# A change to a kernel

A Trainium2 kernel in raw Bass. Each change is traced through the code before it is run; then its result is given, and at the end why.

## The inputs

From the reference program:

~~~python
D_MODEL = 1024
BATCH = 1
SEQ = 1024
DEPTH = 1
N_MEM = 256
Q_BLOCK = 128
RMS_EPS = 1e-6
NEG_INF = -1e30
ROPE_THETA = 10000.0
POS_OFFSET_MAX = 1024
DIFF_HEADS = 8
DIFF_HALF_DIM = 32
DIFF_V_DIM = 2 * DIFF_HALF_DIM
DIFF_QK_WIDTH = DIFF_HEADS * 2 * DIFF_HALF_DIM
DIFF_WIDTH = DIFF_HEADS * DIFF_V_DIM
MLA_HEADS = 8
MLA_Q_RANK = 256
MLA_KV_RANK = 128
MLA_NOPE_DIM = 64
MLA_ROPE_DIM = 32
MLA_QK_DIM = MLA_NOPE_DIM + MLA_ROPE_DIM
MLA_V_DIM = 64
MLA_WIDTH = MLA_HEADS * MLA_V_DIM
MIX_WIDTH = DIFF_WIDTH + MLA_WIDTH
IN_SPLITS = (DIFF_QK_WIDTH,
             2 * DIFF_QK_WIDTH,
             2 * DIFF_QK_WIDTH + DIFF_WIDTH,
             2 * DIFF_QK_WIDTH + DIFF_WIDTH + MLA_Q_RANK,
             2 * DIFF_QK_WIDTH + DIFF_WIDTH + MLA_Q_RANK + MLA_KV_RANK)
IN_PROJ_WIDTH = IN_SPLITS[-1] + MLA_ROPE_DIM
MEM_HEADS = 4
MEM_HEAD_DIM = 128
MEM_WIDTH = MEM_HEADS * MEM_HEAD_DIM
N_GROUPS = 4
EXPERTS_PER_GROUP = 8
N_EXPERTS = N_GROUPS * EXPERTS_PER_GROUP
def setup_inputs(seed=0):
    out = dict(first_inputs(seed))
    for name, value in second_inputs(seed + 1).items():
        if name != "x":
            out[name + "_2"] = value
    return out
def setup_inputs(seed=0):
    import zlib
    import numpy as np
    out = dict(_drawn_inputs(seed))
    spreads = {}
    factors = {'diff_lambda_k2': 7.369,
     'norm_cross_g': 5.804,
     'norm_mem_g': 4.333,
     'b_group_router': 11.488,
     'b_expert_router': 3.342,
     'fox_q_gain_2': 7.179,
     'fox_k_gain_2': 8.0,
     'mlstm_i_bias_2': 200.0,
     'mlstm_h_gain_2': 4.057,
     'swa_q_gain_2': 8.0,
     'swa_k_gain_2': 8.0,
     'swa_sinks_2': 200.0,
     'rel_bias_2': 3.206}
    for name, (base, spread) in spreads.items():
        noise = np.random.default_rng([zlib.crc32(name.encode()), seed]).standard_normal(out[name].shape)
        drawn = base * np.exp(spread * noise) if base else spread * noise
        out[name] = jnp.asarray(drawn.astype(out[name].dtype))
    for name, factor in factors.items():
        out[name] = (out[name] * factor).astype(out[name].dtype)
    return out
~~~

## The kernel

This version passes the check below. Parts that the changes do not touch are left out, as marked.

~~~python
from contextlib import ExitStack
import numpy as np
import concourse.bass as bass
from concourse import mybir
F32 = mybir.dt.float32
F32R = mybir.dt.float32r
I32 = mybir.dt.int32
U32 = mybir.dt.uint32
ALU = mybir.AluOpType
ACT = mybir.ActivationFunctionType
AX = mybir.AxisListType.X
P = 128
S = 1024
D = 1024
ST = S // P
KD = D // P
HALF = 512
# ... lines 18 to 22 left out
MLA_HEADS, MLA_QR, MLA_KVR, NOPE, ROPE, MLA_V = 8, 256, 128, 64, 32, 64
# ... lines 24 to 29 left out
MEM_T, MEM_HEADS, MEM_HD = 256, 4, 128
MEM_W = MEM_HEADS * MEM_HD
GROUPS, PER_GROUP = 4, 8
EXPERTS = GROUPS * PER_GROUP
FF = 256
BLK = 128
N_SPARE = 2 * S // (BLK + 1)
N_BLOCKS = EXPERTS + N_SPARE
SEQUENCE = [0] + [b for n in range(N_SPARE) for b in (2 * n + 1, 2 * n + 2, EXPERTS + n)] + list(range(2 * N_SPARE + 1, EXPERTS))
RAW, RAW_DOWN = 6, 3
NO_TOKEN = 65536.0
ROUNDING = 1.5 * 2.0 ** 23
HD = 64
C_FQ, C_FF, C_CU, C_MQ, C_MI, C_MO, C_SQ = 0, 768, 772, 1540, 2308, 2316, 2572
C_FV, C_MV, C_SV, C_GATES = 512, 2052, 3212, 3340
# ... lines 45 to 51 stand in the diff
GAIN_ROWS = {}
_row = 0
for _name, _count in (("norm_mix_g", 8), ("norm_cross_g", 8), ("norm_mem_g", 8), ("norm_ffn_g", 8),
                      ("attn_norm_2", 8), ("ffn_norm_2", 8), ("mla_out_g", 4), ("mla_q_norm_g", 2),
                      ("mla_kv_norm_g", 1), ("mlstm_h_gain_2", 2), ("conv_w_2", 6)):
    GAIN_ROWS[_name] = (_row, _count)
    _row += _count
for _name in ("diff_out_g", "fox_q_gain_2", "fox_k_gain_2", "swa_q_gain_2", "swa_k_gain_2"):
    GAIN_ROWS[_name] = (_row, 1)
    _row += 1
N_GAINS = _row
SEMS = 32
class Chain:
    def __init__(self, sem):
        self.sem, self.total, self.start, self.count = sem, 0, 0, 0
    def enter(self, i, per):
        self.start, self.count, self.per = self.total + i * per, 0, per
    def leave(self, rounds):
        assert self.count == self.per, (self.count, self.per)
        self.total += rounds * self.per
        self.start, self.count = self.total, 0
# ... lines 73 to 75 left out
    def settle(self):
        self.total += self.count
        self.start, self.count = self.total, 0
class Core:
    def __init__(self, nc, ctx, dram, out, scratch):
        self.nc, self.ctx, self.dram, self.out = nc, ctx, dram, out
        self.scratch = scratch
# ... lines 83 to 85 left out
        self.bank, self.taken = 0, 0
# ... lines 87 to 96 left out
        self.odd_rows_kept = ctx.enter_context(nc.semaphore("odd_rows_kept"))
        self.row_weights_in = [ctx.enter_context(nc.semaphore(f"row_weights_in{b}")) for b in range(2)]
        self.expert_highs = ctx.enter_context(nc.semaphore("expert_up_highs"))
        self.expert_lows = ctx.enter_context(nc.semaphore("expert_up_lows"))
        self.up_weights_in = ctx.enter_context(nc.semaphore("up_weights_in"))
        self.raw_in = [ctx.enter_context(nc.semaphore(f"expert_weights_in{s}")) for s in range(RAW + RAW_DOWN)]
        self.X = sb("X", [P, ST, D])
# ... lines 104 to 113 left out
    def unused(self, name):
        self.names[name] = self.names.get(name, 0) + 1
# ... lines 116 to 121 left out
        self.bank, self.taken = 1 - self.bank, 0
# ... lines 123 to 125 left out
    def sems(self, phase, names):
        n = len(names.split())
        got = self.banks[self.bank][self.taken:self.taken + n]
        assert len(got) == n, phase
        self.taken += n
        return got
# ... lines 132 to 134 left out
    def own(self, engine_name, engine):
        chain = self.chains[engine_name]
        def link(ins):
            value = chain.step()
            ins.then_inc(chain.sem, 1)
            engine.wait_ge(chain.sem, value)
# ... lines 141 to 149 left out
def part(x, *index):
    return tuple(t[index] for t in x) if isinstance(x, tuple) else x[index]
# ... lines 152 to 179 left out
    steps(0, per_round, before=False, own=True)
# ... lines 181 to 183 left out
    steps(rounds, max(lag for lag, _ in stages), before=True, own=False)
def setup(k):
    nc = k.nc
    with k.phase() as ctx:
        rows = k.sb("gain_rows", [N_GAINS, P], ctx=ctx)
        turned = k.ps("turned", [P, N_GAINS], ctx)
        x_in, gains_in, ident_made, gains_turned = k.sems("setup", "x_in gains_in ident_made gains_turned")
        block = ctx.enter_context(nc.Block())
# ... lines 192 to 194 left out
        def _(sp):
            for name, (row, count) in GAIN_ROWS.items():
                if name in doubled:
                    for half in range(2):
# ... lines 199 to 205 left out
        def _(act):
            x = k.dram["x"].rearrange("a (t p) d -> p (a t) d", p=P)
            with act.Fori(0, ST) as t:
                act.dma_start(k.X[:, bass.ds(t, 1), :], x[:, bass.ds(t, 1), :]).then_inc(x_in, 16)
            act.wait_ge(x_in, 16 * ST)
        @block.gpsimd
        def _(pool):
            link = k.own("pool", pool)
            link(nc.gpsimd.memset(k.ident[:], 0.0))
            nc.gpsimd.affine_select(out=k.ident[:], in_=k.ident[:], compare_op=ALU.not_equal, fill=1.0,
                                    base=0, pattern=[[-1, P]], channel_multiplier=1).then_inc(ident_made, 1)
            link(nc.gpsimd.memset(k.ones64[:], 0.0))
            link(nc.gpsimd.memset(k.ones[:], 1.0))
        @block.vector
        def _(dve):
            link = k.own("dve", dve)
            dve.wait_ge(k.chains["pool"].sem, 3)
            link(nc.vector.memset(k.ones64[0:64, 0:64], 1.0))
            link(nc.vector.memset(k.ones64[64:128, 64:128], 1.0))
            dve.wait_ge(gains_turned, 1)
            link(nc.vector.tensor_copy(k.gains[:], turned[:, :]))
        @block.tensor
        def _(pe):
            pe.wait_ge(ident_made, 1)
            pe.wait_ge(gains_in, 16 * n_loads)
            nc.tensor.transpose(turned[:, :], rows[:, :], k.ident[0:N_GAINS, 0:N_GAINS]).then_inc(gains_turned, 1)
        for e in ("dve", "pool"):
            k.chains[e].settle()
def norm_turn(k, phase, X, tiles, gain, HT, rows_out=None, rows_gain=None, save=None):
    nc = k.nc
    pairs = tiles // 2
    with k.phase() as ctx:
# ... lines 238 to 246 left out
        even_squares, odd_squares, mean_ready, root_ready, rstd_ready, scaled_ready, turns, stored, kept0, kept1, highs, lows0, lows1, passed = k.sems(
            phase, "even_squares odd_squares mean_ready root_ready rstd_ready scaled_ready turns stored kept0 kept1 highs lows0 lows1 passed")
        kept, lows = (kept0, kept1), (lows0, lows1)
        block = ctx.enter_context(nc.Block())
# ... lines 251 to 305 left out
            def _(pool):
                pool.sem_inc(lows1, 1)
                with pool.Fori(0, pairs) as i:
                    pool.wait_ge(highs, 2 * i + 2)
                    pool.sem_inc(passed, 1)
                    cols = bass.ds((2 * i + 1) * P, P)
                    nc.gpsimd.tensor_tensor(HT[1][:, :, cols], plain[1][:, :, :], HT[0][:, :, cols],
                                            ALU.subtract).then_inc(lows1, 1)
        if save is not None:
            @block.sync
            def _(sp):
                sp.dma_start(save, X[:, :, :]).then_inc(kept0, 16)
                sp.wait_ge(kept0, 16 + 16)
# ... lines 319 to 332 left out
            def _(sp):
                sp.dma_start(row_gain[:], rows_gain.broadcast_to([P, D])).then_inc(row_gain_in, 16)
                with sp.Fori(0, pairs) as i:
                    for b in range(2):
                        sp.wait_ge(rows_made, 2 * i + b + 1 + 2)
                        sp.dma_start(rows_out[bass.ds((2 * i + b) * P, P), :], gained[b][:]).then_inc(kept[b], 16)
                sp.wait_ge(kept0, 16 * pairs + 16)
                sp.wait_ge(kept1, 16 * pairs + 16)
# ... lines 341 to 353 left out
def project_rows(k, phase, w, n_chunks, src, kc, dest, scale=1.0, gain=None, tokens=S, low=None, column_scale=None):
    nc = k.nc
    to_dram = not isinstance(dest, tuple)
    with k.phase() as ctx:
# ... lines 358 to 362 left out
        acc = [k.ps(f"{phase}_acc{b}", [P, max(tokens, HALF)], ctx) for b in range(2)]
        if gain is not None:
            square = k.sb(f"{phase}_square", [P, S], ctx=ctx)
            norm = k.sb(f"{phase}_norm", [P, S], ctx=ctx)
            sums = k.ps(f"{phase}_sums", [P, S], ctx)
            squared, summed, meaned, rooted = k.sems(phase, "squared summed meaned rooted")
        w_in0, w_in1, products, split, passed, evacuated, stored0, stored1, highs = k.sems(
            phase, "w_in0 w_in1 products split passed evacuated stored0 stored1 highs")
        stores = 1 if low is None else 2
        w_in, stored = (w_in0, w_in1), (stored0, stored1)
        block = ctx.enter_context(nc.Block())
        pairs, tail = n_chunks // 2, n_chunks % 2
        w_view = w.rearrange("(c p) n -> p c n", p=P)
        def chunks(engine, body, start=0):
# ... lines 377 to 383 left out
        def _(sp):
            def load(j, b, r):
                if paired:
                    sp.wait_ge(split, 2 * j + 2)
                else:
                    sp.wait_ge(products, j + 1)
                sp.dma_start(raw[b][:, :, :], w_view[:, :, bass.ds(j * P, P)]).then_inc(w_in[b], 16)
            chunks(sp, load)
        if paired:
            @block.gpsimd
            def _(pool):
                pool.sem_inc(split, 4)
                pool.wait_ge(split, 4 + 4)
                chunks(pool, lambda j, b, r: split_weights(nc, pool, j, b, (w_in[b], 16 * r + 16), raw, weights, products,
                                                           split, passed), start=1)
        @block.tensor
        def _(pe):
# ... lines 401 to 403 left out
            def multiply(j, b, r, sum_last):
                pe.wait_ge(*((split, 2 * j + 2 + 4) if paired else (w_in[b], 16 * r + 16)))
                pe.wait_ge(evacuated, j + 1)
                for c in range(kc):
                    if c == 2 and sum_last:
                        sum_squares(j - 1)
                    for at in range(0, tokens, HALF):
                        to = min(at + HALF, tokens)
# ... lines 412 to 466 left out
            def _(dve):
                split_first(nc, dve, w_in, raw, weights, split)
                def low_part(j, b, r):
                    dve.wait_ge(highs, j + 1)
                    dve.wait_ge(stored[b], 32 * r + 16)
                    nc.vector.scalar_tensor_tensor(out=low_stage[b][:], in0=acc[b][:, 0:tokens],
                                                   scalar=column_scale[:, bass.ds(j, 1)], in1=stage[b][:], op0=ALU.mult, op1=ALU.subtract).then_inc(evacuated, 1)
                chunks(dve, low_part)
        if paired and low is None and gain is None:
            @block.vector
            def _(dve):
                split_first(nc, dve, w_in, raw, weights, split)
# ... lines 479 to 493 left out
def project_tokens(k, phase, loads, n_cols, src, kc, dest, tiles=ST):
    nc = k.nc
    pieces = [(c, min(HALF, n_cols - c)) for c in range(0, n_cols, HALF)]
    with k.phase() as ctx:
        weights = k.sb(f"{phase}_w", [P, kc, n_cols], ctx=ctx)
        tokens = [k.sb(f"{phase}_tokens{b}", [P, kc, P], ctx=ctx) for b in range(2)]
        acc = [k.ps(f"{phase}_acc{b}", [P, 2 * HALF], ctx) for b in range(2)]
        w_in, copied, products, evacuated, passed = k.sems(phase, "w_in copied products evacuated passed")
        block = ctx.enter_context(nc.Block())
        @block.sync
        def _(sp):
            for view, col, n in loads:
                into = weights[:, :, col:col + n]
                if kc == 1:
                    into = into.rearrange("p c (h n) -> p (c h) n", n=view.shape[-1])
                sp.dma_start(into, view).then_inc(w_in, 16)
        if isinstance(src, tuple):
            @block.gpsimd
            def _(pool):
                with pool.Fori(0, tiles // 2) as i:
                    for b in range(2):
                        pool.wait_ge(products, i * 2 + b + 1)
                        pool.sem_inc(passed, 1)
                        high, low = (x[:, 0:kc, bass.ds((i * 2 + b) * P, P)] for x in src)
                        nc.gpsimd.tensor_tensor(tokens[b][:, :, :], high, low, ALU.add).then_inc(copied, 1)
        else:
            @block.scalar
            def _(act):
                with act.Fori(0, tiles // 2) as i:
                    for b in range(2):
                        act.wait_ge(products, i * 2 + b + 1)
                        nc.scalar.activation(tokens[b][:, :, :], src[:, 0:kc, bass.ds((i * 2 + b) * P, P)],
                                             ACT.Copy).then_inc(copied, 1)
# ... lines 527 to 540 left out
        def _(dve):
            dve.sem_inc(evacuated, 2)
            with dve.Fori(0, tiles // 2) as i:
                for b in range(2):
                    dve.wait_ge(products, i * 2 + b + 1 + 2)
                    nc.vector.tensor_copy(row_of(dest, i * 2 + b), acc[b][:, 0:n_cols]).then_inc(evacuated, 1)
def project_values(k, phase, loads, n_cols, src, places, spare=None):
# ... lines 548 to 555 left out
        acc = [k.ps(f"{phase}_acc{b}", [P, count, HALF], ctx) for b in range(2)]
        w_in0, w_in1, w_in2, w_in3, highs, lows, products, evacuated = k.sems(
            phase, "w_in0 w_in1 w_in2 w_in3 highs lows products evacuated")
        w_in = (w_in0, w_in1, w_in2, w_in3)
        block = ctx.enter_context(nc.Block())
        @block.sync
        def _(sp):
            for g in range(groups):
                if g >= 2:
                    sp.wait_ge(lows, (g - 1) * per)
                for view, col, width in loads:
                    sp.dma_start(raw[:, g % 2, :, col:col + width],
                                 view[:, g * per:(g + 1) * per, :]).then_inc(w_in[g], 16)
        @block.scalar
        def _(act):
            for c in range(KD):
                act.wait_ge(w_in[c // per], 16 * len(loads))
                nc.scalar.activation(w[0][:, c, :], raw[:, c // per % 2, c % per, :], ACT.Copy).then_inc(highs, 1)
# ... lines 574 to 597 left out
def project_residual(k, phase, w, src, kc, split_src=False):
    nc = k.nc
    with k.phase() as ctx:
# ... lines 601 to 607 left out
        acc = [k.ps(f"{phase}_acc{b}", [P, S], ctx) for b in range(2)]
        turned = [k.ps(f"{phase}_turned{b}", [P, ST, P], ctx) for b in range(2)]
        w_in0, w_in1, products, split, src_split, passed, evacuated, turns, added = k.sems(
            phase, "w_in0 w_in1 products split src_split passed evacuated turns added")
        w_in = (w_in0, w_in1)
        block = ctx.enter_context(nc.Block())
        w_view = w.rearrange("(c p) n -> p c n", p=P)
        @block.sync
        def _(sp):
            with sp.Fori(0, KD // 2) as i:
                for b in range(2):
                    sp.wait_ge(*((split, 2 * (2 * i + b) + 2) if paired else (products, i * 2 + b + 1)))
                    sp.dma_start(raw[b][:, :, :], w_view[:, :, bass.ds((i * 2 + b) * P, P)]).then_inc(w_in[b], 16)
        if paired:
            @block.gpsimd
            def _(pool):
                pool.sem_inc(split, 4)
                pool.wait_ge(split, 4 + 4)
                with pool.Fori(1, KD // 2) as i:
                    for b in range(2):
                        split_weights(nc, pool, 2 * i + b, b, (w_in[b], 16 * i + 16), raw, weights, products, split, passed)
# ... lines 629 to 681 left out
def first_tokens(k, H, vd):
    nc = k.nc
    with k.phase() as ctx:
# ... lines 685 to 693 left out
        acc = [k.ps(f"ft_acc{b}", [P, DIFF_W], ctx) for b in range(2)]
# ... lines 695 to 698 left out
        w_in = (w_in0, w_in1, w_in2, w_in3)
        block = ctx.enter_context(nc.Block())
        w_view = k.dram["w_in"][0].rearrange("(c p) n -> p c n", p=P)
# ... lines 702 to 705 left out
        def _(sp):
            for c in range(KD):
                if c >= 4:
                    sp.wait_ge(w_lows, c - 3)
                sp.dma_start(raw[c % 4][:], w_view[:, c, COL_VD:COL_CQ]).then_inc(w_in[c % 4], 16)
                if c == 3:
                    sp.dma_start(pos_row_i[:], k.dram["positions"].broadcast_to([P, S])).then_inc(pos_in, 16)
                    with nc.allow_non_contiguous_dma(reason="1024 positions, one to a descriptor"):
                        sp.dma_start(pos_col_i[:], k.dram["positions"].rearrange("a (t p) -> p (a t)", p=P)).then_inc(pos_in, 16)
        @block.gpsimd
        def _(pool):
            link = k.own("pool", pool)
            for h in range(DIFF_HEADS):
                half = (h % 2) * HD
# ... lines 720 to 845 left out
def first_rows(k, H, vm, heads):
# ... lines 847 to 849 left out
    with k.phase() as ctx:
# ... lines 851 to 870 left out
        acc = [k.ps(f"fr_acc{b}", [P, S], ctx) for b in range(2)]
# ... lines 872 to 879 left out
        w_loaded, stored, q_stored = (w_in0, w_in1), (stored0, stored1), (q_stored0, q_stored1)
        block = ctx.enter_context(nc.Block())
        w_view = k.dram["w_in"][0].rearrange("(c p) n -> p c n", p=P)
        w_uq = k.dram["w_mla_uq"].rearrange("l (c p) (h n) -> p (l c) h n", p=P, n=MLA_QK)
        w_ukv = k.dram["w_mla_ukv"].rearrange("l p (h n) -> p (l h) n", n=NOPE + MLA_V)
        half = ROPE // 2
# ... lines 886 to 903 left out
            def store(j):
                m = j - FIRST_DIFF
                sp.wait_ge(stage_highs, m + 1)
                sp.dma_start(k.scratch["qk1"][m * P:(m + 1) * P, :], stage[j % 2][:].bitcast(F32)).then_inc(stored[j % 2], 16)
                sp.wait_ge(stage_lows, m + 1)
                sp.dma_start(k.scratch["qk1_low"][m * P:(m + 1) * P, :], low_stage[:].bitcast(F32)).then_inc(low_stored, 16)
# ... lines 910 to 1195 left out
        sums = k.sb("twin_sums", [P, 3, 2, ST], ctx=ctx)
# ... lines 1197 to 1201 left out
        products, shifted, diff_exps, latent_exps, weighed, mixed, turns, copied, values, inverted, scaled, first_highs, first_lows, latent_highs, latent_lows = k.sems(
            "twin", "products shifted diff_exps latent_exps weighed mixed turns copied values inverted scaled first_highs first_lows latent_highs latent_lows")
        block = ctx.enter_context(nc.Block())
# ... lines 1205 to 1221 left out
        def _(sp):
            load(sp, 1)
            for h in range(2, DIFF_HEADS):
                sp.wait_ge(products, score_of((h - 2) * ST + ST - 1, 2) + 1)
                load(sp, h)
        @block.gpsimd
        def _(pool):
            for h in range(1, DIFF_HEADS):
                b = h % 2
                pool.wait_ge(k.heads_in[b], 16 * TWIN_LOADS * (h // 2 + 1))
                for n, (high, raw) in enumerate((lq[b], lk[b])):
                    nc.gpsimd.tensor_copy(high[0:MLA_QK, :], raw[0:MLA_QK, :].bitcast(F32)).then_inc(latent_highs, 1)
                    pool.wait_ge(latent_highs, 2 * h - 1 + n)
                    nc.gpsimd.tensor_tensor(raw[0:MLA_QK, :], raw[0:MLA_QK, :].bitcast(F32), high[0:MLA_QK, :],
                                            ALU.subtract).then_inc(latent_lows, 1)
# ... lines 1237 to 1407 left out
        acc = k.ps("mix_acc", [P, D], ctx)
# ... lines 1409 to 1419 left out
        w_in, x_in = (w_in0, w_in1, w_in2, w_in3), (x_in0, x_in1, x_in2, x_in3)
        block = ctx.enter_context(nc.Block())
        w_view = w.rearrange("(c p) n -> p c n", p=P)
# ... lines 1423 to 1730 left out
        H = pair(k, "mix_h", [P, KD, S], ctx)
# ... lines 1732 to 1744 left out
        W = pair(k, "cross_ws", [P, MEM_HEADS, D], ctx)
# ... lines 1746 to 1757 left out
        acc = k.ps("cross_acc", [P, D], ctx)
# ... lines 1759 to 1768 left out
        kept = (kept0, k.odd_rows_kept)
        block = ctx.enter_context(nc.Block())
# ... lines 1771 to 1794 left out
        def _(pool):
            pool.wait_ge(row_gain_in, 16)
            pool.wait_ge(v_products, 1)
            for t in range(ST):
                pool.wait_ge(scaled_rows, t + 1)
                if t >= 2:
                    pool.wait_ge(kept[t % 2], 16 * (t // 2))
                nc.gpsimd.tensor_tensor(by_chunk(gained[:, t % 2, :]), in_order(scaled[t % 2][:]), in_order(row_gain[:]),
                                        ALU.mult).then_inc(rows_made, 1)
# ... lines 1804 to 2014 left out
        block = ctx.enter_context(nc.Block())
        @block.sync
        def _(sp):
            sp.dma_start(tile[:, :, :], view).then_inc(loaded, 16)
            sp.wait_ge(loaded, 16)
def route(k, logits, slots, weights, spare_rows, slot_of_block, rows, raw, first_up, load_main):
    nc = k.nc
    E, G, EG = EXPERTS, GROUPS, PER_GROUP
# ... lines 2023 to 2033 left out
        ratio, total = sb("ratio", [P, ST]), sb("total", [P, ST])
        hot = [sb(f"hot{c}", [P, ST, E]) for c in range(2)]
        both, before = sb("both", [P, ST, E]), sb("before", [P, ST + 1, E])
        earlier = sb("earlier", [P, P])
# ... lines 2038 to 2044 left out
        jump, late = sb("jump", [P, E]), sb("late", [P, ST, E])
# ... lines 2046 to 2055 left out
        block = ctx.enter_context(nc.Block())
# ... lines 2057 to 2067 left out
        def _(sp):
            for i in range(3):
                for m in range(3):
                    load_main(sp, i, m)
# ... lines 2072 to 2207 left out
        hidden = k.sb("moe_hidden", [P, 2, P], ctx=ctx)
# ... lines 2209 to 2213 left out
        down = k.ps("moe_down", [P, D], ctx)
# ... lines 2215 to 2218 left out
        stored, up_highs, up_lows = (stored0, stored1), k.expert_highs, k.expert_lows
        gathered = (k.soft["rows_gathered0"], k.soft["rows_gathered1"])
        over_in = [k.soft[f"spare_weights{s}"] for s in range(RAW + RAW_DOWN)]
        block = ctx.enter_context(nc.Block())
# ... lines 2223 to 2327 left out
            def store(i):
                act.wait_ge(downs, i + 1)
                if i >= 2:
                    act.wait_ge(stored[i % 2], 16 * (i // 2))
                nc.scalar.activation(y[i % 2][:], down[:], ACT.Copy).then_inc(y_ready, 1)
                act.wait_ge(y_ready, i + 1)
                act.dma_start(y_out[SEQUENCE[i]], y[i % 2][:]).then_inc(stored[i % 2], 16)
# ... lines 2335 to 2399 left out
    H, B, W2 = 4, 32, 3 * P
    w_in = k.dram["w_in_2"][0]
# ... lines 2402 to 2415 left out
        index = k.sb("wb_index", [B, 1], ctx=ctx)
# ... lines 2417 to 2426 left out
        acc = [k.ps(f"pr_acc{b}", [P, S], ctx) for b in range(2)]
        sums = k.ps("pr_sums", [P, S], ctx)
# ... lines 2429 to 2436 left out
        w_loaded, stored = k.row_weights_in, (stored0, stored1)
        block = ctx.enter_context(nc.Block())
        w_view = w_in.rearrange("(c p) n -> p c n", p=P)
# ... lines 2440 to 2457 left out
            def store(j):
                sp.wait_ge(*left(j))
                sp.dma_start(chunks[j][2], stage[j % 2][:]).then_inc(stored[j % 2], 16)
# ... lines 2461 to 2699 left out
def swiglu_up(k, hidden, HT, w_next, early, up_first):
    nc = k.nc
    RING, BANKS, LEAD, PART = 8, 8, 6, KD // 2
# ... lines 2703 to 2705 left out
        sums = [k.sb(f"up_sum{n}", [P, PART, P], ctx=ctx) for n in range(4)]
# ... lines 2707 to 2709 left out
        bank = [k.ps(f"up_bank{n}", [P, HALF], ctx) for n in range(BANKS)]
# ... lines 2711 to 2718 left out
        w_in = (k.up_weights_in, w_in1)
        block = ctx.enter_context(nc.Block())
# ... lines 2721 to 2848 left out
            def subtract(out, a, b, sem):
                nc.vector.tensor_tensor(out, a, b, ALU.subtract).then_inc(sem, 1)
# ... lines 2851 to 2960 left out
def gated_attention(k, HT, v2, vm, biases, sinks, fox_y, ml_y, swa_y):
# ... lines 2962 to 2965 left out
    with k.phase() as ctx:
# ... lines 2967 to 2976 left out
        sums = k.sb("ga_sums", [P, 2, ST], ctx=ctx)
# ... lines 2978 to 2994 left out
        head_in, row_in, stored = (head_in0, head_in1), (row_in0, row_in1), (stored0, stored1)
        block = ctx.enter_context(nc.Block())
        plain = k.scratch["plain"]
        w_view = k.dram["w_in_2"][0].rearrange("(c p) n -> p c n", p=P)
# ... lines 2999 to 3002 left out
        w, at = [], 0
# ... lines 3004 to 3122 left out
        def _(pool):
            nc.gpsimd.memset(causal[:], 0.0).then_inc(made, 1)
            nc.gpsimd.memset(before_mask[:], 0.0).then_inc(made, 1)
            pool.wait_ge(made, 2)
            nc.gpsimd.affine_select(out=causal[:, S - P:S], in_=causal[:, S - P:S], compare_op=ALU.is_ge,
                                    fill=NEG, base=0, pattern=[[-1, P]], channel_multiplier=1).then_inc(made, 1)
            nc.gpsimd.affine_select(out=before_mask[:], in_=before_mask[:], compare_op=ALU.is_ge, fill=NEG, base=0,
                                    pattern=[[1, P]], channel_multiplier=-1).then_inc(made, 1)
        @block.tensor
        def _(pe):
            def score(n):
# ... lines 3134 to 3142 left out
                for at in range(0, width, HALF):
                    to = min(at + HALF, width)
# ... lines 3145 to 3287 left out
        def _(dve):
# ... lines 3289 to 3324 left out
            def scale_head(g):
                dve.wait_ge(values, (g + 1) * ST)
                dve.wait_ge(exps, (g + 1) * ST)
                total = sums[:, g % 2, :]
# ... lines 3329 to 3416 left out
def merge_branches(k, branches, merged, HT, w_next, next_raw):
    nc = k.nc
    RING, NB = 6, len(branches)
    with k.phase() as ctx:
        y_pair = [part(HT, slice(None), b, slice(None)) for b in range(4)] + [part(pair(k, f"mb_y{b}", [P, S], ctx), slice(None)) for b in range(4, RING)]
        w_pair = [part(HT, slice(None), 4 + b, slice(None)) for b in range(4)] + [part(pair(k, f"mb_w{b}", [P, D], ctx), slice(None)) for b in range(4, RING)]
        spare = k.sb("mb_spare", [P, KD, S], ctx=ctx)
# ... lines 3424 to 3431 left out
        w_in, gate_in = (w_in0, w_in1, w_in2, w_in3), (gate_in0, gate_in1, gate_in2, gate_in3)
        block = ctx.enter_context(nc.Block())
# ... lines 3434 to 3533 left out
def mixer_tokens(k, slots, weights, HT, v2, vm, x_rows, spare, first_raw, next_raw):
    nc = k.nc
    W = 5 * P
    with k.phase() as ctx:
# ... lines 3538 to 3545 left out
        acc = [k.ps(f"mt_acc{b}", [P, 2, HALF], ctx) for b in range(2)]
# ... lines 3547 to 3550 left out
        w_in = (w_in0, w_in1, w_in2, w_in3)
        gathered = [k.soft[f"outputs_gathered{b}"] for b in range(4)]
        block = ctx.enter_context(nc.Block())
# ... lines 3554 to 3559 left out
        def _(sp):
# ... lines 3561 to 3565 left out
            def load_next():
                w_view = k.dram["w_in_2"][0].rearrange("(c p) n -> p c n", p=P)
# ... lines 3568 to 3754 left out
def merged_residual(k, merged, w, x_rows, gain, H, spare, up_first):
    nc = k.nc
    PART = 4
    with k.phase() as ctx:
        W = pair(k, "mr_ws", [P, KD, D], ctx)
# ... lines 3760 to 3762 left out
        acc = [k.ps(f"mr_acc{n}", [P, D], ctx) for n in range(2)]
# ... lines 3764 to 3768 left out
        w_in, x_in, kept = (w_in0, w_in1, w_in2, w_in3), (x_in0, x_in1, x_in2), (kept0, kept1, kept2)
        block = ctx.enter_context(nc.Block())
        w_view = w.rearrange("(c p) n -> p c n", p=P)
# ... lines 3772 to 3776 left out
        def _(sp):
# ... lines 3778 to 3783 left out
            def store_x(t):
                sp.wait_ge(added, t + 1)
                sp.wait_ge(scales, t + 1)
                sp.dma_start(x_rows[:, t, :], x_tile[t % 3]).then_inc(kept[t % 3], 16)
            for c in range(4, KD):
                sp.wait_ge(w_lows, c - 3)
                sp.dma_start(raw[c % 4], w_view[:, c, :]).then_inc(w_in[c % 4], 16)
            for t in range(3):
                load_x(t)
            for m, name in enumerate(("w_gate_2", "w_up_2")):
                view = k.dram[name][0].rearrange("(c p) n -> p c n", p=P)
                sp.dma_start(up_first[:, m, :, :], view[:, :, 0:P]).then_inc(k.up_weights_in, 16)
# ... lines 3796 to 3799 left out
            for n in range(3):
                sp.wait_ge(kept[n], 16 * len(range(n, ST, 3)))
        @block.tensor
        def _(pe):
# ... lines 3804 to 3809 left out
            for t in range(ST):
                if t >= 2:
                    pe.wait_ge(added, t - 1)
                for c in range(KD):
# ... lines 3814 to 3818 left out
                    for h in range(2):
                        last = add_product(nc, acc[t % 2][:, h * HALF:(h + 1) * HALF], part(m_pair[m % 3], slice(None), c % PART, slice(None)),
                                           part(W, slice(None), c, slice(h * HALF, (h + 1) * HALF)), c == 0, c == KD - 1)
# ... lines 3822 to 3830 left out
        def _(act):
            def weight(c):
                if c >= 4:
                    act.wait_ge(w_in[c % 4], 16)
                nc.scalar.activation(W[0][:, c, :], raw[c % 4], ACT.Copy).then_inc(w_highs, 1)
# ... lines 3836 to 3839 left out
            def square(t):
                act.wait_ge(added, t + 1)
# ... lines 3842 to 3851 left out
            def high_out(t):
                act.wait_ge(gained, t + 1)
                nc.scalar.activation(H[0][:, :, tile_cols(t)], merged[:, :, tile_cols(t)], ACT.Copy).then_inc(highs, 1)
# ... lines 3855 to 3875 left out
        def _(dve):
            link = k.own("dve", dve)
            def weight(c):
                dve.wait_ge(w_highs, c + 1)
                nc.vector.tensor_tensor(W[1][:, c, :], raw[c % 4], W[0][:, c, :], ALU.subtract).then_inc(w_lows, 1)
# ... lines 3881 to 3884 left out
            def add_rows(t):
                dve.wait_ge(products, t + 1)
                dve.wait_ge(x_in[t % 3], 16 * (t // 3) + 16)
                nc.vector.tensor_tensor(x_tile[t % 3], x_tile[t % 3], acc[t % 2][:], ALU.add).then_inc(added, 1)
# ... lines 3889 to 3897 left out
            def low_out(t):
                dve.wait_ge(highs, t + 1)
                nc.vector.tensor_tensor(H[1][:, :, tile_cols(t)], merged[:, :, tile_cols(t)], H[0][:, :, tile_cols(t)], ALU.subtract).then_inc(lows, 1)
# ... lines 3901 to 3925 left out
def second_mixer(k, slots, weights, HT, up_first):
    nc = k.nc
    w_in = k.dram["w_in_2"][0]
    H = 4
    x_rows = k.scratch["x_rows"].rearrange("(t p) d -> p t d", p=P)
    with ExitStack() as ctx:
        fox_y = k.sb("fox_y", [P, 2, S], ctx=ctx)
        conv_y = up_first[:, :, :, :].rearrange("p m c n -> p m (c n)")
        ml_y = k.sb("ml_y", [P, 2, S], ctx=ctx)
        swa_y = k.sb("swa_y", [P, 4, S], ctx=ctx)
        with ExitStack() as inner:
            k.head_gains = k.sb("head_gains", [P, 9], ctx=inner)
            k.a_col = k.sb("a_col", [P, ST, H], ctx=inner)
            k.floor_col = k.sb("floor_col", [P, ST, H], ctx=inner)
            v2 = k.sb("v2", [P, ST, 3 * P], ctx=inner)
            vm = k.sb("vm", [P, ST, H, HD + 1], ctx=inner)
            sinks = k.sb("sinks", [P, 8], ctx=inner)
            biases = conv_y[:, :, :].rearrange("p c (h n) -> p (c h) n", n=2 * P)
            with ExitStack() as projecting:
# ... lines 3945 to 3947 left out
                mixer_tokens(k, slots, weights, HT, v2, vm, x_rows, (fox_y, conv_y, ml_y, swa_y), first_raw, raw)
                mixer_rows(k, HT, vm, biases, sinks, (fox_y, ml_y, swa_y), raw)
            gated_attention(k, HT, v2, vm, biases, sinks, fox_y, ml_y, swa_y)
        spare = [y[:, c, :] for y, chunks in ((fox_y, 2), (ml_y, 2), (swa_y, 4)) for c in range(chunks)]
        w_merge = k.dram["w_merge_out_2"][0]
        merge_branches(k, [("w_fox_out_2", fox_y, 2, 0), ("w_mlstm_out_2", ml_y, 2, 2), ("w_swa_out_2", swa_y, 4, 3),
                           ("w_conv_out_2", conv_y, 2, 1)], k.X, HT, w_merge, spare[0:4])
        merged_residual(k, k.X, w_merge, x_rows, k.gain("ffn_norm_2"), HT, spare, up_first)
def store(k, view, tile):
    nc = k.nc
    with k.phase() as ctx:
        (stored,) = k.sems("store", "stored")
        block = ctx.enter_context(nc.Block())
        @block.sync
        def _(sp):
            sp.dma_start(view, tile).then_inc(stored, 16)
            sp.wait_ge(stored, 16)
def swiglu(k, H, up_first):
# ... lines 3966 to 4003 stand in the diff
        @block.sync
        def _(sp):
            for j in range(EARLY, N):
                n, c = divmod(j, C)
# ... lines 4008 to 4047 stand in the diff
                n, c = divmod(j, C)
                if j >= EARLY:
                    act.wait_ge(h_in[j % RING], 16 * len(range(j % RING if j % RING >= EARLY else j % RING + RING, j + 1, RING)))
# ... lines 4051 to 4067 stand in the diff
            for j in range(N):
                n, c = divmod(j, C)
                pe.wait_ge(h_lows, j + 1)
                pe.wait_ge(w_lows, j + 1)
# ... lines 4072 to 4077 stand in the diff
                        last.then_inc(tiles_done, 1)
                last.then_inc(products, 1)
        @block.vector
        def _(dve):
            def low_parts(j):
                dve.wait_ge(h_highs, j + 1)
# ... lines 4084 to 4110 stand in the diff
            for t in range(TILES):
                add_tile(6, t)
def dump(k, tile):
    nc = k.nc
    with k.phase() as ctx:
        (stored,) = k.sems("dump", "stored")
        block = ctx.enter_context(nc.Block())
        @block.sync
        def _(sp):
            sp.dma_start(k.out.rearrange("a (t p) d -> p (a t) d", p=P), tile[:, :, :]).then_inc(stored, 16)
            sp.wait_ge(stored, 16)
def program(nc, dram, out):
    with ExitStack() as ctx:
        scratch = {name: nc.dram_tensor(f"scratch_{name}", shape, F32, kind="Internal").ap() for name, shape in (
# ... lines 4125 to 4128 left out
            ("x_rows", (S, D)), ("gates", (4 * D, S)), ("conv", (256, S)), ("hidden", (7 * HALF_FF * P, HALF)), ("debug", (1280, S)))}
# ... lines 4130 to 4138 left out
        H = pair(k, "second_h", [P, KD, S], None)
        up_first = k.sb("up_raw0", [P, 2, KD, P])
        second_mixer(k, slots, weights, H, up_first)
        swiglu(k, H, up_first)
def build(nc, inputs):
    dram = {}
    for name, a in inputs.items():
        dram[name] = nc.dram_tensor(f"in_{name}_dram", a.shape, mybir.dt.from_np(a.dtype), kind="ExternalInput").ap()
# ... lines 4147 to 4157 left out
~~~

## The check

Each version is built for the chip and then run in the instruction-level simulator with its race detector on. The run must end, and the outputs must be finite and agree with the reference within bounds. A version can fail by a data race, a semaphore race, a deadlock, NaN or inf, wrong values, a read of memory that it has not written, or a refusal by the build. The simulator fills memory that was never written with NaN and refuses most reads of bytes that still belong to an earlier tile. The race detector takes semaphore waits and drains, with what follows from them, as order. Queue order serves between TensorE's matmuls and transposes, except in the row-tile case below; on another engine it does not order a compute instruction's write after an earlier compute instruction's read, whatever the distance. It also counts as data races, when nothing orders them, two engines on one PSUM bank and 32-partition quadrant, reads included; two matmuls from different row tiles of one tiling mode into one bank and quadrant; and two Pool instructions in which different Q7 cores both read or both write the same 16 partitions, the cores being counted from each operand's start partition. A wait on an engine's compute instruction covers its earlier compute instructions. Most reads of SBUF or PSUM bytes last written under another tensor's name are refused, padding included.

## Change 1, to the kernel above

~~~diff
--- before.py
+++ after.py
@@ -45,7 +45,7 @@
 D_FF = 2816
 FFC = D_FF // P
 HALF_FF = FFC // 2
-HID_A11, HID_A12, HID_S4, HID_S1, HID_S2, HID_S3, HID_A22 = range(7)
+HID_A11, HID_S1, HID_S2, HID_S3, HID_A12, HID_A22, HID_S4 = range(7)
 WINDOW = 128
 GATE_SLOTS = 130
 SLOTS = 16 * ST
@@ -3966,38 +3966,46 @@
     x_rows = k.scratch["x_rows"].rearrange("(t p) d -> p t d", p=P)
     early = [[k.X[:, at + n // 2, n % 2 * HALF:(n % 2 + 1) * HALF] for n in range(4)] for at in (6, 4)]
     swiglu_up(k, k.scratch["hidden"], H, k.dram["w_down_2"][0], early, up_first)
-    project_down(k, k.dram["w_down_2"][0], k.scratch["hidden"], x_rows, k.out.rearrange("a (t p) d -> p (a t) d", p=P), H, early)
-def project_down(k, w, hidden_rows, saved, out, spare, early):
+    project_down(k, k.dram["w_down_2"][0], k.scratch["hidden"], x_rows, k.out.rearrange("a (t p) d -> p (a t) d", p=P), H, early, up_first)
+def project_down(k, w, hidden_rows, saved, out, spare, early, kept):
     nc = k.nc
     C, RING, WAYS, EARLY, TILES = HALF_FF, 6, 4, 4, ST // 2
     B11, B12, B21, B22 = range(4)
-    plain_block = {0: B11, 1: B21, 2: B22}
-    summed_block = {3: B12, 4: B22, 5: B11, 6: B21}
-    into = [(0, 1, 2, 3), (0,), (1,), (1, 3), (1, 2, 3), (2, 3), (2,)]
+    A11_B11, S1_T1, S2_T2, S3_T3, A12_B21, A22_T4, S4_B22 = range(7)
+    source_of = {A11_B11: B11, S1_T1: B12, S2_T2: B12, S3_T3: B11, A12_B21: B21, A22_T4: B12, S4_B22: B22}
+    fresh = {A11_B11: B11, S1_T1: B12, S2_T2: B22, A12_B21: B21}
+    C11, C12, C21, C22, TOTAL = range(5)
+    into = {A11_B11: (C11,), S1_T1: (C12, C22), S2_T2: (TOTAL, C12), S3_T3: (TOTAL, C21, C22), A12_B21: (C11,),
+            A22_T4: (C21,), S4_B22: (C12,)}
     N = 7 * C
     with k.phase() as ctx:
         W = k.sb("down_blocks", [P, 4, C, HALF], ctx=ctx)
         raw = [k.sb(f"down_rows{b}", [P, HALF], ctx=ctx) for b in range(RING)]
         w_pair = [part(spare, slice(None), b, slice(0, HALF)) for b in range(RING)]
         h_pair = [part(spare, slice(None), b, slice(HALF, S)) for b in range(RING)]
+        total = kept[:, :, :, :].rearrange("p m c n -> p (m c n)").rearrange("p (t n) -> p t n", n=HALF)
         acc = [[k.ps(f"down_acc{n}_{t}", [P, HALF], ctx) for t in range(TILES)] for n in range(2)]
-        names = [f"w_in{b}" for b in range(WAYS)] + [f"h_in{b}" for b in range(RING)] + [f"late_in{b}" for b in range(WAYS)]
+        names = [f"w_in{b}" for b in range(WAYS)] + [f"h_in{b}" for b in range(RING)]
         arrived = k.sems("down", " ".join(names))
-        w_in, h_in, late_in = arrived[0:WAYS], arrived[WAYS:WAYS + RING], arrived[WAYS + RING:]
-        first_in, x_in, w_highs, w_lows, h_highs, h_lows, t1s, t2s, t3s, t4s, products, tiles_done, added, stored = k.sems(
-            "down", "first_in x_in w_highs w_lows h_highs h_lows t1s t2s t3s t4s products tiles_done added stored")
+        w_in, h_in = arrived[0:WAYS], arrived[WAYS:]
+        (x_in0, x_in1, w_highs, w_lows, h_highs, h_lows, sums, firsts, products, tiles_done, copied, added, stored) = k.sems(
+            "down", "x_in0 x_in1 w_highs w_lows h_highs h_lows sums firsts products tiles_done copied added stored")
+        x_in = (x_in0, x_in1)
         block = ctx.enter_context(nc.Block())
         w_view = w.rearrange("(i c p) (j n) -> p i j c n", p=P, c=C, n=HALF)
         early_w, early_h = early
-        def weight_of(b, c):
-            return w_view[:, b // 2, b % 2, c, :]
+        fetched = [(n, c) for n in range(7) if n in fresh for c in range(C)][EARLY:]
+        def fetch_count(n, c):
+            at = fetched.index((n, c))
+            return w_in[at % WAYS], 16 * (at // WAYS + 1)
+        def used(n, c):
+            return (w_highs, n * C + c + 1) if n in (A11_B11, A12_B21) else (sums, C * (n - S1_T1) + c + 1)
         def rows_of(j):
             return early_h[j] if j < EARLY else raw[j % RING][:]
         def block_of(j):
-            n, c = divmod(j, C)
-            return early_w[j] if j < EARLY else W[:, {**plain_block, **summed_block}[n], c, :]
+            return early_w[j] if j < EARLY else W[:, source_of[j // C], j % C, :]
         def out_tile(b, t):
-            return k.X[:, b // 2 * TILES + t, b % 2 * HALF:(b % 2 + 1) * HALF]
+            return total[:, t, :] if b == TOTAL else k.X[:, b // 2 * TILES + t, b % 2 * HALF:(b % 2 + 1) * HALF]
         order = [(n, t, b) for n in range(7) for t in range(TILES) for b in into[n]]
         def add_count(n, t, b):
             return order.index((n, t, b)) + 1
@@ -4008,40 +4016,25 @@
                 if j >= EARLY + RING:
                     sp.wait_ge(h_lows, j - RING + 1)
                 sp.dma_start(raw[j % RING][:], hidden_rows[j * P:(j + 1) * P, :]).then_inc(h_in[j % RING], 16)
-                if n in plain_block:
-                    if j >= EARLY + WAYS:
-                        sp.wait_ge(w_highs, j - WAYS + 1)
-                    sp.dma_start(W[:, plain_block[n], c, :], weight_of(plain_block[n], c)).then_inc(w_in[j % WAYS], 16)
-                if 8 <= j < 8 + ST:
-                    if j - 8 == TILES:
-                        sp.wait_ge(w_lows, EARLY)
-                        sp.wait_ge(h_lows, EARLY)
-                    sp.dma_start(k.X[:, j - 8, :], saved[:, j - 8, :]).then_inc(x_in, 16)
-                if C + 8 <= j < C + 8 + EARLY:
-                    sp.dma_start(W[:, B11, j - C - 8, :], weight_of(B11, j - C - 8)).then_inc(first_in, 16)
-                if 3 * C - 6 <= j < 4 * C - 6:
-                    late = j - 3 * C + 6
-                    if late >= WAYS:
-                        sp.wait_ge(t1s, late - WAYS + 1)
-                    sp.dma_start(W[:, B12, late, :], weight_of(B12, late)).then_inc(late_in[late % WAYS], 16)
-        @block.gpsimd
-        def _(pool):
-            def subtract(to, a, b, c, sem):
-                nc.gpsimd.tensor_tensor(W[:, to, c, :], W[:, a, c, :], W[:, b, c, :], ALU.subtract).then_inc(sem, 1)
-            for c in range(C):
-                pool.wait_ge(t1s, c + 1)
-                pool.wait_ge(w_lows, 2 * C + c + 1)
-                subtract(B22, B22, B12, c, t2s)
-            for c in range(C):
-                pool.wait_ge(t2s, c + 1)
-                subtract(B11, B22, B11, c, t3s)
-            for c in range(C):
-                subtract(B21, B22, B21, c, t4s)
+                if n in fresh:
+                    at = fetched.index((n, c))
+                    if at >= WAYS:
+                        sp.wait_ge(*used(*fetched[at - WAYS]))
+                    b = fresh[n]
+                    sp.dma_start(W[:, b, c, :], w_view[:, b // 2, b % 2, c, :]).then_inc(w_in[at % WAYS], 16)
+                for half, start in enumerate((6, C + 4)):
+                    if start <= j < start + TILES:
+                        if half and j == start:
+                            sp.wait_ge(firsts, EARLY)
+                            sp.wait_ge(w_lows, EARLY)
+                            sp.wait_ge(h_lows, EARLY)
+                        t = half * TILES + j - start
+                        sp.dma_start(k.X[:, t, :], saved[:, t, :]).then_inc(x_in[half], 16)
         @block.scalar
         def _(act):
-            def store(b):
+            def store(n, b):
                 for t in range(TILES):
-                    act.wait_ge(added, add_count(max(n for n in range(7) if b in into[n]), t, b))
+                    act.wait_ge(added, add_count(n, t, b))
                     at = b // 2 * TILES + t
                     act.dma_start(out[:, at, b % 2 * HALF:(b % 2 + 1) * HALF], out_tile(b, t)).then_inc(stored, 16)
             for j in range(N):
@@ -4051,17 +4044,24 @@
                 if j >= RING:
                     act.wait_ge(products, j - RING + 1)
                 nc.scalar.activation(h_pair[j % RING][0], rows_of(j), ACT.Copy).then_inc(h_highs, 1)
-                if n in plain_block and j >= EARLY:
-                    act.wait_ge(w_in[j % WAYS], 16 * (j // WAYS))
-                if n in summed_block:
-                    act.wait_ge((t1s, t2s, t3s, t4s)[n - 3], c + 1)
+                if n in (A11_B11, A12_B21) and j >= EARLY:
+                    act.wait_ge(*fetch_count(n, c))
+                if n in (S1_T1, S2_T2, S3_T3):
+                    act.wait_ge(sums, C * (n - S1_T1) + c + 1)
+                if n == A22_T4:
+                    act.wait_ge(sums, 3 * C + c + 1)
                 nc.scalar.activation(w_pair[j % RING][0], block_of(j), ACT.Copy).then_inc(w_highs, 1)
-                if j == 3 * C + 2:
-                    store(0)
-                if j == 6 * C + 4:
-                    store(1)
-            store(3)
-            store(2)
+                if EARLY <= j < 2 * EARLY:
+                    nc.scalar.activation(W[:, B11, j - EARLY, :], early_w[j - EARLY], ACT.Copy).then_inc(firsts, 1)
+                if n == 1 and 5 <= c < 5 + TILES:
+                    act.wait_ge(products, C)
+                    nc.scalar.activation(total[:, c - 5, :], acc[0][c - 5][:], ACT.Copy).then_inc(copied, 1)
+                if j == 5 * C:
+                    store(S3_T3, C22)
+                if j == 6 * C:
+                    store(A12_B21, C11)
+            store(A22_T4, C21)
+            store(S4_B22, C12)
             act.wait_ge(stored, 16 * 4 * TILES)
         @block.tensor
         def _(pe):
@@ -4072,6 +4072,8 @@
                 for t in range(TILES):
                     if c == 0 and n >= 2:
                         pe.wait_ge(added, add_count(n - 2, t, into[n - 2][-1]))
+                        if n == 2:
+                            pe.wait_ge(copied, t + 1)
                     last = add_product(nc, acc[n % 2][t][:], part(h_pair[j % RING], slice(None), slice(t * P, (t + 1) * P)),
                                        w_pair[j % RING], c == 0, c == C - 1)
                     if j == N - 1 and t < TILES - 1:
@@ -4084,27 +4086,49 @@
                 nc.vector.tensor_tensor(h_pair[j % RING][1], rows_of(j), h_pair[j % RING][0], ALU.subtract).then_inc(h_lows, 1)
                 dve.wait_ge(w_highs, j + 1)
                 nc.vector.tensor_tensor(w_pair[j % RING][1], block_of(j), w_pair[j % RING][0], ALU.subtract).then_inc(w_lows, 1)
-            def first_sum(c):
-                dve.wait_ge(late_in[c % WAYS], 16 * (c // WAYS + 1))
-                if c == 0:
-                    dve.wait_ge(first_in, 16 * EARLY)
-                nc.vector.tensor_tensor(W[:, B12, c, :], W[:, B12, c, :], W[:, B11, c, :], ALU.subtract).then_inc(t1s, 1)
+            def add_blocks(n, c):
+                to, a, b = {S1_T1: (B12, B12, B11), S2_T2: (B12, B22, B12), S3_T3: (B11, B12, B11), A22_T4: (B12, B12, B21)}[n]
+                if n in fresh:
+                    dve.wait_ge(*fetch_count(n, c))
+                if n == S1_T1:
+                    dve.wait_ge(firsts, EARLY)
+                if n == S1_T1 and c >= EARLY:
+                    dve.wait_ge(*fetch_count(A11_B11, c))
+                if n == S2_T2:
+                    dve.wait_ge(w_lows, S1_T1 * C + c + 1)
+                if n == S3_T3:
+                    dve.wait_ge(sums, C * (S2_T2 - S1_T1) + c + 1)
+                if n == A22_T4:
+                    dve.wait_ge(w_lows, S2_T2 * C + c + 1)
+                    dve.wait_ge(*fetch_count(A12_B21, c))
+                nc.vector.tensor_tensor(W[:, to, c, :], W[:, a, c, :], W[:, b, c, :], ALU.subtract).then_inc(sums, 1)
             def add_tile(n, t):
-                if n == 0 and t == 0:
-                    dve.wait_ge(x_in, 16 * ST)
+                if t == 0 and n < 2:
+                    dve.wait_ge(x_in[n], 16 * TILES)
                 if n == 6 and t < TILES - 1:
                     dve.wait_ge(tiles_done, t + 1)
                 else:
                     dve.wait_ge(products, C * (n + 1))
                 for b in into[n]:
-                    if n >= 1:
-                        dve.wait_ge(added, add_count(max(m for m in range(n) if b in into[m]), t, b))
-                    x = out_tile(b, t)
-                    nc.vector.tensor_tensor(x, x, acc[n % 2][t][:], ALU.subtract if n == 6 else ALU.add).then_inc(added, 1)
+                    if n == S2_T2 and b == TOTAL:
+                        dve.wait_ge(copied, t + 1)
+                    if n == S3_T3 and b == TOTAL:
+                        dve.wait_ge(added, add_count(S2_T2, t, TOTAL))
+                    if n in (S2_T2, S3_T3) and b != TOTAL:
+                        dve.wait_ge(added, add_count(n, t, TOTAL))
+                    priors = [m for m in range(n) if b in into[m] and b != TOTAL]
+                    if priors:
+                        dve.wait_ge(added, add_count(priors[-1], t, b))
+                    x, more = out_tile(b, t), acc[n % 2][t][:]
+                    if n in (S2_T2, S3_T3) and b != TOTAL:
+                        more = total[:, t, :]
+                    nc.vector.tensor_tensor(x, x, more, ALU.subtract if n == A22_T4 else ALU.add).then_inc(added, 1)
+            summed = [(n, c) for n in (S1_T1, S2_T2, S3_T3, A22_T4) for c in range(C)]
             for j in range(N):
                 n, c = divmod(j, C)
-                if 3 * C - 1 <= j < 4 * C - 1:
-                    first_sum(j - 3 * C + 1)
+                for m, d in summed:
+                    if j == m * C + d - 2:
+                        add_blocks(m, d)
                 low_parts(j)
                 if n >= 1 and 5 <= c < 5 + TILES:
                     add_tile(n - 1, c - 5)
~~~

### Trace

1. The diff, in order.
- `HID_*`: the seven hidden blocks are renumbered in DRAM scratch.
- The call to `project_down` gains `up_first` as `kept`. New tables are `source_of`, `fresh` and `into`, and a fifth target `TOTAL` sits in a view of `kept`.
- Semaphores: `late_in`, `first_in` and `t1s..t4s` go. `x_in0/1`, `sums`, `firsts` and `copied` come.
- Sync: DMAs into `W` follow `fetched`, and the x loads are split into halves at j=6 and j=15.
- The Pool block is removed.
- ScalarE: new waits, `firsts` copies of `early_w` into `W[B11]`, copies of `acc[0][t]` into `total`, and moved stores.
- TensorE: n=2 also waits on `copied`.
- VectorE: `add_blocks` forms T1..T4, and `add_tile` has new waits and operands.

2. Does the algebra still hold? `S1_T1` makes B12 := B12-B11 (T1). `S2_T2` makes B12 := B22-T1 (T2). `S3_T3` makes B11 := T2-B11 = B22-B12 (T3). `A22_T4` makes B12 := T2-B21 (T4). With P1 to P7 as the products in table order, C11 = P1+P5. TOTAL = P1+P3, then +P4. C12 = P2+(P1+P3)+P7. C21 = TOTAL-P6 and C22 = P2+TOTAL. Each tile starts from x once. This is the Winograd form, and only `A22_T4` is subtracted, so the values are right. The hidden rows are written by `HID_*` names in lines left out.

3. Space and semaphores. `kept` is [P,2,8,128], which is 2048 fp32 per partition, exactly four tiles of 512 for `total`. It is allocated outside the phases, so nothing grows. Semaphores are 4+6+13=23, against 4+6+4+14=28 before.

4. Fetch counts. C=11, EARLY=4, WAYS=4. `fetched` starts (0,4)..(0,10), then (1,0)..(1,10), (2,*) and (4,*), 40 entries in all.
- at=0: `w_in[0]` goes to 16.
- at=4, (0,8): Sync waits `w_highs` >= 5, and ScalarE reached its fifth increment only after `w_in[0]` >= 16.
- at=11, (1,4): waits for `used(1,0)`, `sums` >= 1.
- at=39: waits on fetched[35]=(4,6), `w_highs` >= 51.
Each reuse follows a wait on the earlier full count, so no two DMAs are in flight on one `w_in` semaphore. That closes the semaphore race question for `w_in`.

5. Can VectorE and Sync block each other? `add_blocks(1,0)` runs at j=9 and needs the DMA that Sync issues at j=11. Sync there needs `h_lows` >= 6 and `w_highs` >= 8, and VectorE has already made 9 lows. For d=4 VectorE sits at j=13 and Sync at j=15 needs `h_lows` >= 10. For `S2_T2`, VectorE at j=20+d needs Sync's j=22+d, whose `h_lows` need is 17+d. At j=53 T4 needs (4,0), issued at j=44. Each is met.

6. Block overwrites in `W`. T2 over T1 waits `w_lows` >= 12+c, which follows ScalarE's read through `w_highs`. T3 over B11 comes after all n=0 highs and after `S1_T1` has read B11, since `sums` is awaited. T4 over T2 waits `w_lows` >= 23+c. The `S3_T3` read of B12 is also covered, because VectorE's low part at n=3 waits `w_highs`, which follows ScalarE's wait on `sums`. The blocks stay ordered.

7. The X tiles. Tiles 4..7 hold the early rows and weights. At j=15 Sync waits `firsts` >= 4, `w_lows` >= 4 and `h_lows` >= 4, so ScalarE's copies and both engines' splits are finished. `add_tile(0,0)` waits `x_in[0]` >= 64 and `add_tile(1,0)` waits `x_in[1]` >= 64; C22 is the first use of tiles 4..7. These close.

8. The new ScalarE read of PSUM. In the ScalarE loop, after `w_highs` of the same j:
`act.wait_ge(products, C)`
`nc.scalar.activation(total[:, c - 5, :], acc[0][c - 5][:], ACT.Copy).then_inc(copied, 1)`
It runs at j=16..19 for t=0..3. Each `acc[0][t]` is [P, HALF] fp32, 2048 bytes, one full bank on all four quadrants. Who else touches it then? VectorE, at `if n >= 1 and 5 <= c < 5 + TILES`, calls `add_tile(0, c - 5)` at the same j=16..19, and it reads `acc[n % 2][t][:]` = `acc[0][t]`.

9. Is there an order between these two reads? For n=0, `add_tile` waits `x_in[0]` >= 64 (t=0 only) and `products` >= 11. `into[A11_B11]` is only C11. The `copied` wait is guarded by `n == S2_T2 and b == TOTAL`, and `priors` is empty. Before it, `low_parts(16)` waits `h_highs` >= 17 and `w_highs` >= 17. ScalarE increments `w_highs` to 17 before it issues the copy of t=0, so those waits do not cover the copy. They become true just as the copy starts. The next mark, `h_highs` 18, is awaited only in `low_parts(17)`, after `add_tile(0,0)`.

10. The other direction: could ScalarE wait for VectorE's add? Before the copy at j=16 it waits `h_in`, `products` >= 11 (j-RING+1=11), `sums` >= 6 and `products` >= 11. `sums` 6 is made by `add_blocks(1,5)` at VectorE's j=14, before `add_tile(0,0)`. The last trip is alike: at j=19 ScalarE needs `sums` >= 9, made at VectorE's j=17, and `products` >= 14; `add_tile(0,3)` follows `low_parts(19)`, needing `w_highs` >= 20 only. No `added` wait stands there. All four pairs are unordered. The Trainium skill's page on PSUM says two engines on one bank and quadrant at once collide, reads against reads included, and that the chip does not arbitrate.

11. Remaining places. TensorE at n=2, t=0 waits `added` for (0,0) and `copied` >= 1, so its overwrite of `acc[0]` is covered. `total` is written by ScalarE, then updated by VectorE after `copied` >= t+1, and each later use waits on `added`. Stores at j=55 and j=66 wait for adds made at VectorE's j=49..52 and j=60..63, so no cycle.

12. Weighing. Arithmetic, fetch order, block reuse and progress hold. The one fault is ScalarE's copy of `acc[0][t]` beside VectorE's `add_tile(0,t)` on the same bank, with nothing ordering them in either direction, in four places. The expected failure is a PSUM bank conflict reported as a data race.

Verdict before the run: it fails with a data race (chance of passing: 4 in 100).

### Result

The version failed with a data race.

~~~text
PsumBankConflict: PSUM bank conflict (core 0): DVE READ(down_acc0_0) and the earlier Activation READ(down_acc0_0) both use PSUM bank 0, partitions 0-31, and nothing orders them: the earlier instruction is Activation instruction #1887 and engine DVE is only synchronized with Activation instructions through #1886.
Prior Instruction I-27745 : ACT Activation wait:S[bank1_18]>=11 out=[dt.float32@up_raw0_set:[[2048, 128], [1, 512]]] in=[dt.float32@down_acc0_0_set:[[512, 128], [1, 512]], 0, 1, 0] func=ActivationFunctionType.Copy  update:S[bank1_20]++1
Current Instruction I-29278 : DVE TensorTensor wait:S[bank1_18]>=11 out=[dt.float32@X_set:[[8192, 128], [1, 512]]] in=[dt.float32@X_set:[[8192, 128], [1, 512]], dt.float32@down_acc0_0_set:[[512, 128], [1, 512]]] op=AluOpType.add  update:S[bank1_21]++1
~~~

## Trying a fix

Steps 8 to 10 already name this fault: DVE's `add_tile(0, 0)` and Activation instruction #1887, the copy into `total`, both read `down_acc0_0` in PSUM bank 0, with DVE synchronized only through #1886. Waiting on `copied` before the n=0 add orders all four pairs.

~~~diff
--- before.py
+++ after.py
@@ -4111,5 +4111,5 @@
                     dve.wait_ge(products, C * (n + 1))
                 for b in into[n]:
-                    if n == S2_T2 and b == TOTAL:
+                    if n == A11_B11 or n == S2_T2 and b == TOTAL:
                         dve.wait_ge(copied, t + 1)
                     if n == S3_T3 and b == TOTAL:
~~~

Each `add_tile(0, t)` now waits for `copied` >= t+1, so VectorE reads a bank only after ScalarE's copy of it. No cycle follows: at t=3 ScalarE needs `sums` >= 9 and `products` >= 14, both fed by VectorE work before that add. No semaphore or space is added. The remaining risk is a second fault hidden behind this one, in the `total` updates or the left-out writers of the hidden rows. Chance of passing: 86 in 100.

The patched version passed the check.

The run confirms that making `add_tile(0, t)` wait for `copied` closes the reported conflict, and no second fault showed in the simulator; the patched version was not run on a chip. This is a cure: the two reads become ordered. It gives up their overlap on a bank. TensorE's own `copied` wait at n=2 now follows from its `added` wait.

## Why change 1 failed

Rule: two engines on one PSUM bank and quadrant must be ordered, reads included; the check and the Trainium skill's PSUM page both say so. In the original `project_down` ScalarE read no accumulator, so VectorE was each bank's lone reader, and the `products`, `tiles_done` and `added` waits ordered it with TensorE's writes.

A chip would be exposed too: the skill page measured ScalarE and VectorE reads colliding, with an error status and mostly wrong data. This kernel on a chip: not run.

The trace in hindsight. Steps 8 to 10 decided it, and they hold. The message names the t=0 pair; t=1 to 3 follow from the same code, but the message does not name them. Step 2's "so the values are right" rests partly on left-out lines, those that write the hidden rows. The failing run does not show the trace's closures on fetch order, block reuse and progress. The patched version keeps those lines and passed the check, which supports them, and the values, in the simulator.

To carry over. When a change adds a PSUM read on a second engine, look for an order, from one wait or a chain of waits, between it and every access by another engine to that bank and quadrant, reads as well as writes. Two readers on different engines that both wait on the same matmul count are not ordered with each other by that wait.
